# A change to a kernel

A Trainium2 kernel in Tile for eight cores. Each change is traced through the code before it is run; then its result is given, and at the end why.

## The inputs

From the reference program:

~~~python
D_MODEL = 1024
BATCH = 1
SEQ = 512
DEPTH = 1
GRID_W = 64
CTX_LEN = 256
F_GROUP_W = 128
F_WIDTH = D_MODEL // 2
F_GROUPS = F_WIDTH // F_GROUP_W
D_INNER = (3 * D_MODEL) // 2
SSD_HEAD_DIM = 64
SSD_HEADS = D_INNER // SSD_HEAD_DIM
SSD_GROUPS = 4
D_STATE = 128
CONV_W = 3
CHUNK = 128
CONV_CH = D_INNER + 2 * SSD_GROUPS * D_STATE
N_BRANCH = 2
P_IN = F_WIDTH + D_INNER + CONV_CH + 2 * SSD_HEADS + N_BRANCH * D_MODEL
N_EXPERTS = 16
EC_FACTOR = 2
EXPERT_FF = D_MODEL
N_MOD = 6
RMS_EPS = 1e-6
kernel_name = "hybrid_fnet_ssd_ec_moe_dit_block"
_drawn_inputs = setup_float32
def setup_float32(seed: int = 0) -> dict:
    key = jax.random.key(0)
    ks = jax.random.split(key, 32)
    nrm = lambda k, shape, s: jax.random.normal(k, shape, jnp.float32) * s
    L = DEPTH
    dt0 = jnp.exp(jax.random.uniform(ks[12], (L, 2, SSD_HEADS), jnp.float32, np.log(1e-3), np.log(1e-1)))
    return {
        'x': nrm(ks[0], (BATCH, SEQ, D_MODEL), 1.0),
        'c': nrm(ks[1], (BATCH, D_MODEL), 1.0),
        'ctx': nrm(ks[2], (BATCH, CTX_LEN, D_MODEL), 1.0),
        'c_ctx': nrm(ks[3], (D_MODEL,), 1.0),
        'w_mod': nrm(ks[4], (L, D_MODEL, N_MOD * D_MODEL), 0.5 * D_MODEL ** -0.5),
        'b_mod': nrm(ks[5], (L, N_MOD * D_MODEL), 0.02),
        'norm_mix_pre': 1.0 + nrm(ks[6], (L, D_MODEL), 0.05),
        'norm_mix_post': 1.0 + nrm(ks[7], (L, D_MODEL), 0.05),
        'norm_ffn_pre': 1.0 + nrm(ks[8], (L, D_MODEL), 0.05),
        'norm_ffn_post': 1.0 + nrm(ks[9], (L, D_MODEL), 0.05),
        'w_in': nrm(ks[10], (L, D_MODEL, P_IN), D_MODEL ** -0.5),
        'conv_w': nrm(ks[11], (L, CONV_W, CONV_CH), CONV_W ** -0.5),
        'conv_b': nrm(ks[13], (L, CONV_CH), 0.02),
        'dt_bias': dt0 + jnp.log(-jnp.expm1(-dt0)),
        'a_log': jnp.log(jax.random.uniform(ks[14], (L, 2, SSD_HEADS), jnp.float32, 1.0, 16.0)),
        'd_skip': 1.0 + nrm(ks[15], (L, SSD_HEADS), 0.1),
        'ssd_norm': 1.0 + nrm(ks[16], (L, D_INNER), 0.05),
        'w_fourier': nrm(ks[17], (L, F_WIDTH, D_MODEL), F_WIDTH ** -0.5),
        'w_ssd_out': nrm(ks[18], (L, D_INNER, D_MODEL), D_INNER ** -0.5),
        'b_gate': nrm(ks[19], (L, N_BRANCH, D_MODEL), 0.1),
        'w_out': nrm(ks[20], (L, D_MODEL, D_MODEL), D_MODEL ** -0.5),
        'w_router': nrm(ks[21], (L, D_MODEL, N_EXPERTS), D_MODEL ** -0.5),
        'w_e_gate': nrm(ks[22], (L, N_EXPERTS, D_MODEL, EXPERT_FF), D_MODEL ** -0.5),
        'w_e_up': nrm(ks[23], (L, N_EXPERTS, D_MODEL, EXPERT_FF), D_MODEL ** -0.5),
        'w_e_down': nrm(ks[24], (L, N_EXPERTS, EXPERT_FF, D_MODEL), EXPERT_FF ** -0.5),
    }
def setup_float32(seed=0):
    import zlib
    import numpy as np
    out = dict(_drawn_inputs(seed))
    spreads = {}
    factors = {'c_ctx': 2.756, 'norm_ffn_post': 3.822}
    for name, (base, spread) in spreads.items():
        noise = np.random.default_rng([zlib.crc32(name.encode()), seed]).standard_normal(out[name].shape)
        drawn = base * np.exp(spread * noise) if base else spread * noise
        out[name] = __import__('jax').numpy.asarray(drawn.astype(out[name].dtype))
    for name, factor in factors.items():
        out[name] = (out[name] * factor).astype(out[name].dtype)
    return out
def setup_inputs():
    return {k: jnp.asarray(v).astype(jnp.bfloat16) for k, v in setup_float32(0).items()}
~~~

## The kernel

This version passes the check below. Parts that the changes do not touch are left out, as marked.

~~~python
import ml_dtypes
import numpy as np
import concourse.bass as bass
from concourse import mybir
from concourse.libnrt import PhysicalAddress, get_dma_mask_from_physical, logical_to_physical_core_id
F32 = mybir.dt.float32
F16 = mybir.dt.float16
BF = mybir.dt.bfloat16
ALU = mybir.AluOpType
ACTF = mybir.ActivationFunctionType
AX = mybir.AxisListType
ALL8 = (("core_a", "core_b", "hbm"))
GROUPS = [list(range(8))]
EPS = 1e-6
def input_shard_spec():
    return {
        "w_e_gate": (None, ALL8, None, None),
        "w_e_up": (None, ALL8, None, None),
        "w_e_down": (None, ALL8, None, None),
    }
def _consts():
    bf = ml_dtypes.bfloat16
# ... lines 23 to 31 left out
    io = np.tile(np.arange(64)[None, :], (128, 2))
# ... lines 33 to 42 left out
    for r in range(8):
        h = slice(64 * (r % 2), 64 * (r % 2) + 64)
        fch[r] = np.concatenate([cc[:, h], sc[:, h], -cc[:, h], -sc[:, h], cc[:, h]], axis=1)
    sel = np.zeros((8, 80, 128), bf)
# ... lines 47 to 54 left out
def kernel(tc, ins, outs):
    E_ = mybir.EngineType
    with tc.manual_schedule(engines={E_.PE, E_.Activation, E_.DVE, E_.SP}):
        _kernel(tc, ins, outs)
def _kernel(tc, ins, outs):
    E_ = mybir.EngineType
    nc = tc.nc
    out = outs[0]
    idb_n, tri_n, ch_n, seq_n, fch_n, sel_n, own_n, f32_n = _consts()
    idb_d = nc.inline_tensor(idb_n, name="idbc")
    tri_d = nc.inline_tensor(tri_n, name="tric")
    ch_d = nc.inline_tensor(ch_n, name="chc")
    seq_d = nc.inline_tensor(seq_n, name="seqc")
    fch_d = nc.inline_tensor(fch_n, name="fchc")
    sel_d = nc.inline_tensor(sel_n, name="selc")
    own_d = nc.inline_tensor(own_n, name="ownc")
    f32_d = nc.inline_tensor(f32_n, name="f32c")
    sy, ac, ve, gp, pe = nc.sync, nc.scalar, nc.vector, nc.gpsimd, nc.tensor
    with (
        tc.tile_pool(name="big", bufs=1) as bigp,
        tc.tile_pool(name="sb", bufs=1) as sb,
        tc.tile_pool(name="ps", bufs=1, space=bass.MemoryType.PSUM) as psp,
    ):
        slot = dict(
            xin="A", t1a="B", t1b="C", wmod="D", hT="E", win="F", scr="G", scr2="H", cv1="I",
            cv2="A", ws0="B", ws1="C", wo="D", gate0="G", up0="F", gate1="E", HF="H", down0="C",
            up1="A", down1="B", YE="I",
        )
        def big(name, shape, dt=BF):
            return bigp.tile(shape, dt, name=name, tag="big" + slot[name])
        cur = [sb]
        def T(name, shape, dt=F32, tag=None):
            return cur[0].tile(shape, dt, name=name, tag=tag or name)
        def P0(name, shape, dt=F32):
            return sb.tile(shape, dt, name=name, tag=name)
        def Wt(name, shape, dt=F32):
            return cur[0].tile(shape, dt, name=name, tag="w", bufs=7)
        def PS(name, shape, dt=F32, tag="pp", bufs=4):
            return psp.tile(shape, dt, name=name, tag=tag, bufs=bufs)
        def SM(name, shape, dt=F32):
            return psp.tile(shape, dt, name=name, tag="sm", bufs=2)
        def mm(o, l, r, start=True, stop=True, **kw):
            return pe.matmul(o, l, r, start=start, stop=stop, skip_group_check=True, **kw)
        def warm(n, x4=None):
            p = PS("warm", [128, 512], tag="yA", bufs=1)
            for _ in range(n):
                mm(p[:], IDB, x4 if x4 is not None else xo[:])
        def rpow(dst, src, scale=1.0):
            ac.activation(dst, src, ACTF.Ln, bias=epst[:, 0:1], scale=scale)
            ac.activation(dst, dst, ACTF.Exp, scale=-0.5)
        def exch(stream, moves, **kw):
            kind = kw.get("kind", "repeat")
            with tc.collective(replica_groups=GROUPS, shared_outs=[m[0] for m in moves], sems=len(moves), stream=stream) as cc:
                for sem, (d, s_, pat) in zip(cc.sems, moves):
                    cc.remote_dma_broadcast_einops(d, s_, remote_sem=sem, **{kind: pat})
                for sem, (d, s_, pat) in zip(cc.sems, moves):
                    cc.wait_inc(sem, 16, acquire=[d])
        ac.preload_act_table_set("natural_log_exp_and_others")
        epst = T("epst", [128, 1], F32)
        gp.memset(epst[:], EPS)
        xin = big("xin", [128, 6, 1024])
        t1s = [big("t1a", [128, 4, 768], F32), big("t1b", [128, 4, 768], F32)]
# ... lines 117 to 120 left out
        scr2 = big("scr2", [128, 8192], F16)
        cv1 = big("cv1", [128, 4096], F32)
        seqt = scr2[:, 0:1024].rearrange("p (a b c) -> p a b c", a=2, b=4)
        dU = scr2[:, 4096:7168].rearrange("p (d h c t) -> p d h c t", d=2, h=3, c=4)
        pvA = T("pvA", [128, 128], BF)
        cvr = T("cvr", [5, 512], BF)
        bgr = T("bgr", [2, 128], BF)
        gp.memset(cvr[:], 0.0)
        idb = T("idb", [128, 256], BF)
        trt = T("trt", [128, 768], F16)
# ... lines 131 to 133 left out
        wm0 = wmod[:, 0:2048].rearrange("p (k n) -> p k n", k=8)
        wm1 = wmod[:, 2048:6144].rearrange("p (k n) -> p k n", k=8)
        xr = ins["x"][0].rearrange("(t p) d -> p t d", p=128)
        WM = ins["w_mod"][0].rearrange("(k p) n -> p k n", p=128)
        W = ins["w_in"][0].rearrange("(k p) n -> p k n", p=128)
# ... lines 139 to 156 left out
        dso = T("dso", [128, 3], BF)
        pg_ = gp.partition_id()
        gg_ = pg_ // 2
        cw = ins["conv_w"][0]
        cbv = ins["conv_b"][:, :]
        for lo, n, o in ((0, 192, pg_ * 192), (256, 128, gg_ * 128 + 1536), (384, 128, gg_ * 128 + 2048)):
            gp.dma_start(cvr[0:3, lo : lo + n], cw[:, bass.ds(o, n)])
            gp.dma_start(cvr[3:4, lo : lo + n], cbv[:, bass.ds(o, n)])
        gp.dma_start(cvr[4:5, 0:128], ins["ssd_norm"][:, bass.ds(pg_ * 192 + 64, 128)])
        gp.dma_start(cvr[4:5, 192:256], ins["ssd_norm"][:, bass.ds(pg_ * 192, 64)])
        sy.dma_start(wdt[:].rearrange("p k a b -> p k (a b)"), W[:, :, 4608:4656])
        fch = T("fch", [128, 320], F16)
# ... lines 169 to 172 left out
        G = T("G", [128, 8, 2, 64], F32)
        YF = T("YF", [128, 8, 2, 64], F16)
        SSQ = T("SSQ", [128, 8, 64], F32)
        IDB, O15 = idb[:, 0:128], idb[:, 128:256]
        U, L, SL, SU, ONE, IDH = [trt[:, 128 * i : 128 * i + 128] for i in range(6)]
        PE0, PE1, BLK = [cht[:, 128 * i : 128 * i + 128] for i in range(3)]
        JQ = cht[:, 384:448]
        IOTA = cht[:, 448:576]
        S2 = cht[0:64, 576:608]
        IDF = f32t[:, 0:128]
        HSUM = f32t[:, 128:256]
        SLOT = f32t[:, 256:257]
        early = tc.tile_pool(name="early", bufs=1)
# ... lines 186 to 188 left out
        ac.activation(sil[:], cTb[:], ACTF.Exp, scale=-1.0)
        ve.tensor_scalar(sil[:], sil[:], 1.0, None, ALU.add)
        ve.reciprocal(sil[:], sil[:])
        ve.tensor_tensor(sil[:], sil[:], cTb[:], ALU.mult)
        cs4 = T("cs4", [128, 8, 4], F16)
        silv = sil[:].rearrange("p c k -> p k c")
        ve.tensor_copy(cs4[:, :, 0:2], silv)
        ve.tensor_tensor(cs4[:, :, 2:4], silv, cs4[:, :, 0:2], ALU.subtract)
        ss = T("ss", [128, 6], F32)
        ss1 = T("ss1", [128, 1], F32)
# ... lines 199 to 201 left out
        def sq(t):
            if t == 1:
                ve.tensor_tensor_reduce(scr[:, 1024:2048], xin[:, t, :], xin[:, t, :], 1.0, 0.0, ALU.mult, ALU.add, ss1[:])
                ac.copy(ss[:, 1:2], ss1[:])
                return
            ac.activation(scr[:, 0:1024], xin[:, t, :], ACTF.Square, accum_out=ss[:, t : t + 1])
        def tr(t):
            px = PS("hpx", [128, 8, 128], BF)
            for k in range(8):
                pe.transpose(px[:, k, :], xin[:, t, 128 * k : 128 * k + 128], IDB)
            pxs[t] = px
# ... lines 213 to 232 left out
        scale(1, between=3)
        mp = PS("modps", [128, 2, 4], tag="yA", bufs=1)
        for b in range(2):
            for k in range(8):
                mm(mp[:, b, :], wm0[:, k, 128 * b : 128 * b + 128], cs4[:, k, :], start=(k == 0), stop=(k == 7))
        mloc = T("mloc", [128, 2, 2], F32)
        mlo = T("mlo", [128, 2, 2], F32)
        ve.tensor_copy(mlo[:], mp[:, :, 2:4])
        ve.tensor_tensor(mloc[:], mp[:, :, 0:2], mlo[:], ALU.add)
        mall = P0("mall", [128, 8, 4], F32)
        exch("x0", [(mall[:], mloc[:].rearrange("p a b -> p (a b)"), "R p f -> S p R f")])
        ve.tensor_copy(win[0:1, 0, 0:1], mloc[0:1, 0, 0:1])
        sy.dma_start(win[:, :, 0:192], W[:, :, bass.ds(ps_ * 192 + 2048, 192)])
# ... lines 246 to 251 left out
        sy.dma_start(dso[:], ins["d_skip"][0][bass.ds(ps_ * 3, 3)].partition_broadcast(128))
        sy.dma_start(wm1, WM[:, :, bass.ds(ps_ * 512 + 2048, 512)])
        sy.dma_start(bgr[:], ins["b_gate"][0].rearrange("a (b c) -> (a b) c", c=128)[bass.ds(ps_ * 2, 2), :])
        sy.dma_start(win[:, :, 768:1024], W[:, :, bass.ds(ps_ * 256 + 4656, 256)])
# ... lines 256 to 264 left out
        for t in (2, 3):
            tr(t)
        pv = P0("pv", [128, 128], F32)
        p_ = PS("pvps", [128, 80], BF, tag="yB", bufs=1)
        pe.transpose(p_[:], pvA[0:80, :], IDB[0:80, 0:80])
        ve.tensor_copy(pv[:, 0:80], p_[:])
# ... lines 271 to 275 left out
        rpow(rs[:, 4:6], ss[:, 4:6], scale=1.0 / 1024)
        mods = P0("mods", [128, 48, 2], F32)
        ve.tensor_tensor(mods[:, 0:16, :], mall[:].rearrange("p r (b c) -> p (r b) c", c=2), pv[:, 0:16].unsqueeze(2).to_broadcast([128, 16, 2]), ALU.add)
        gx = P0("gx", [128, 8, 2], F32)
        ve.tensor_scalar(gx[:], mods[:, 8:16, :], 1.0, None, ALU.add)
        ve.tensor_tensor(gx[:], gx[:], pv[:, 48:56].unsqueeze(2).to_broadcast([128, 8, 2]), ALU.mult)
        CX, XX = (512, 768), (0, 512)
        cx, xx = slice(512, 768), slice(0, 512)
        wdo = T("wdo", [128, 8, 2, 3], BF)
        ve.tensor_copy(wdo[:], wdt[:, :, :, bass.ds(pid_v * 3, 3)])
        pvb = P0("pvb", [128, 24], F32)
        p2_ = PS("pvps2", [128, 24], BF, tag="yB", bufs=1)
        for i in range(4):
            pe.transpose(p2_[:, 6 * i : 6 * i + 5], cvr[:, 128 * i : 128 * i + 128], IDB[0:5, 0:5])
        warm(6, xin[:, 5, 0:512])
        def affine(k, r, i, onv):
            src = t1s[k // 4][:, k % 4, :]
            if onv:
                ve.tensor_scalar(hT[:, k, r], src[:, r], gx[:, k, i : i + 1], mods[:, k, i : i + 1], ALU.mult, ALU.add)
            else:
                ac.activation(hT[:, k, r], src[:, r], ACTF.Identity, bias=mods[:, k, i : i + 1], scale=gx[:, k, i : i + 1])
        for k in range(8):
            affine(k, xx, 0, k % 3 != 1)
        for i in range(4):
            ve.tensor_copy(pvb[:, 6 * i : 6 * i + 5], p2_[:, 6 * i : 6 * i + 5])
        for t in (4, 5):
            scale(t)
        def proj(blks, rng, tags=None):
            os_ = [PS("prj", [128, 512], tag=t, bufs=4 if t == "pp" else 1) for t in (tags or ["pp"] * len(blks))]
            n = rng[1] - rng[0]
            for k in range(8):
                for o, blk in zip(os_, blks):
                    mm(o[:, 0:n], win[:, k, 128 * blk : 128 * blk + 128], hT[:, k, rng[0] : rng[1]], start=(k == 0), stop=(k == 7))
            return os_
        def conv_a(o, j, np_, n, a_):
            P = slice(0, np_)
            ac.activation(a_, o[P, 0:n], ACTF.Identity, bias=pvb[P, 6 * j + 3 : 6 * j + 4], scale=pvb[P, 6 * j + 1 : 6 * j + 2])
        def conv_v(o, j, np_, nrow, rl, a_):
            P = slice(0, np_)
            w = lambda k: pvb[P, 6 * j + k : 6 * j + k + 1]
            av_ = a_.rearrange("p (r l) -> p r l", r=nrow)
            ov = o[P, 0 : nrow * rl].rearrange("p (r l) -> p r l", r=nrow)
            ve.scalar_tensor_tensor(av_[:, :, 1:rl], ov[:, :, 0 : rl - 1], w(0), av_[:, :, 1:rl], ALU.mult, ALU.add)
            ve.scalar_tensor_tensor(av_[:, :, 0 : rl - 1], ov[:, :, 1:rl], w(2), av_[:, :, 0 : rl - 1], ALU.mult, ALU.add)
        cv2 = big("cv2", [128, 4096], F32)
        aB, a0, a1 = cv1[:, 0:768], cv1[:, 768:1536], cv1[0:64, 1536:2304]
        aC, sz12 = cv1[:, 2304:2816], cv1[:, 2816:3328]
        sz0 = cv1[64:128, 3328:3840]
        z0p = cv2[64:128, 2048:2560]
        gT = cv2[:, 0:1024].rearrange("p (a q) -> p a q", a=2)
        szw12, szw0 = cv2[:, 1024:1536], cv2[64:128, 1536:2048]
        bT = T("bT", [128, 768], F16)
        cTt = T("cTt", [128, 512], F16)
        xs0 = T("xs0", [128, 768], F16)
        xs1 = T("xs1", [64, 768], F16)
        uT = T("uT", [128, 512], F16)
        dtp = T("dt", [128, 6, 6], F32)
        dtr = T("dtr", [128, 6, 6], F32)
        dte = T("dte", [128, 6, 6], F32)
        dt = dtp
        dtA = T("dtA", [128, 6, 6], F32)
        dth = T("dth", [128, 6, 6], F16)
        dtf = T("dtf", [128, 6, 6], F16)
        av = T("av", [128, 6], F32)
        dI = T("dI", [128, 3, 128], F16)
        def dtmm(t0, t1):
            dp = SM("dtps", [128, 4, 6])
            for t in range(t0, t1):
                for k in range(8):
                    mm(dp[:, t - t0, :], hT[:, k, 128 * t : 128 * t + 128], wdo[:, k, :, :].rearrange("p a b -> p (a b)"), start=(k == 0), stop=(k == 7))
            return dp
        def dtraw(dp, t0, t1):
            n = t1 - t0
            ve.tensor_tensor(dtr[:, t0:t1], dp[:, 0:n], dbo[:].rearrange("p a b -> p (a b)").unsqueeze(1).to_broadcast([128, n, 6]), ALU.add)
        def softp(t0, t1):
            ts = slice(t0, t1)
            ac.activation(dte[:, ts], dtr[:, ts], ACTF.Abs)
            ac.activation(dte[:, ts], dte[:, ts], ACTF.Exp, scale=-1.0)
            ac.activation(dte[:, ts], dte[:, ts], ACTF.Ln, bias=1.0)
        def dtfin(t0, t1):
            ts = slice(t0, t1)
            ve.scalar_tensor_tensor(dt[:, ts], dtr[:, ts], 0.0, dte[:, ts], ALU.max, ALU.add)
            ve.scalar_tensor_tensor(dtA[:, ts], dt[:, ts], -1.0, av[:].unsqueeze(1).to_broadcast([128, t1 - t0, 6]), ALU.mult, ALU.mult)
            ve.tensor_scalar(dth[:, ts], dtA[:, ts], -30000.0, None, ALU.max)
            ve.tensor_copy(dtf[:, ts], dt[:, ts])
# ... lines 361 to 366 left out
        for k in (0, 2):
            affine(k, cx, 1, False)
        conv_a(oB, 2, 128, 512, aB[:, xx])
        dtraw(dpx, 0, 4)
        softp(0, 4)
        dtfin(0, 4)
        for k in (4, 6):
            affine(k, cx, 1, False)
        conv_v(oB, 2, 128, 8, 64, aB[:, xx])
        conv_a(o0, 0, 128, 512, a0[:, xx])
        ac.copy(z0p, o1[64:128, :])
        conv_a(o1, 1, 64, 512, a1[:, xx])
        dpc = dtmm(4, 6)
        (oBc,) = proj((4,), CX, ["yA"])
        (o0c,) = proj((0,), CX, ["yB"])
        (oC,) = proj((5,), XX)
        (o1c,) = proj((1,), CX)
# ... lines 384 to 386 left out
        for d, tri in ((0, U), (1, L)):
            gp.tensor_tensor(
                dU[:, d],
                tri.unsqueeze(1).unsqueeze(1).to_broadcast([128, 3, 4, 128]),
# ... lines 391 to 395 left out
        E = scr[:, 3072:4608].rearrange("p (h t) -> p h t", h=3)
        Mm = scr[:, 4608:6144].rearrange("p (h t) -> p h t", h=3)
        WW = scr[:, 6144:7680].rearrange("p (h t) -> p h t", h=3)
        W2 = T("W2", [128, 3, 512], F16)
        for d, (tri, dst) in enumerate(((U, WW), (L, W2[:]))):
            gp.tensor_tensor(
                dst.rearrange("p h (c t) -> p h c t", c=4),
                tri.unsqueeze(1).unsqueeze(1).to_broadcast([128, 3, 4, 128]),
# ... lines 404 to 409 left out
        conv_a(o0c, 0, 128, 256, a0[:, cx])
        conv_a(oC, 3, 128, 512, aC)
        conv_v(o1, 1, 64, 8, 64, a1[:, xx])
        conv_v(oBc, 2, 128, 1, 256, aB[:, cx])
        conv_v(o0c, 0, 128, 1, 256, a0[:, cx])
        conv_a(o1c, 1, 64, 256, a1[:, cx])
        conv_v(oC, 3, 128, 8, 64, aC)
        conv_v(o1c, 1, 64, 1, 256, a1[:, cx])
        cumx = SM("cum", [128, 60])
        cum = cumx[:, 0:36].rearrange("p (a t h) -> p a t h", a=2, t=6)
        for q, (mat, d) in enumerate([(SL, 0), (SU, 1)]):
            v = slice(3 * d, 3 * d + 3)
            mm(cum[:, q], mat, dth[:, :, v], start=True, stop=False)
            tt, ts = (4, 5) if d == 0 else (5, 4)
            mm(cum[:, q, tt], ONE, dth[:, ts, v], start=False, stop=True)
        mm(cumx[:, 36:60].rearrange("p (d h c) -> p d h c", d=2, h=3), ONE, dthc)
        wstx = T("wst", [128, 60], F32)
# ... lines 427 to 433 left out
        ac.activation(xs1[:], a1, ACTF.Silu)
        ac.activation(cTt[:], aC, ACTF.Silu)
        (o2,) = proj((2,), XX, ["yA"])
        (o3,) = proj((3,), XX, ["yB"])
        ac.activation(sz12, o2[:], ACTF.Silu)
        ac.activation(sz0, z0p, ACTF.Silu)
        bgp = SM("bgp", [128, 2], BF)
        pe.transpose(bgp[:], bgr[:], IDB[0:2, 0:2])
        bgc = P0("bgc", [128, 2], F32)
        ac.preload_act_table_set("exp_and_others")
        for h in range(3):
# ... lines 445 to 448 left out
        def tok(t):
            ts = slice(128 * t, 128 * t + 128)
            pt = PS("tps", [128, 320], F16)
            pe.transpose(pt[:, 0:128], bT[:, ts], IDH)
            pe.transpose(pt[:, 128:256], xs0[:, ts], IDH)
            pe.transpose(pt[:, 256:320], xs1[:, ts], IDH[0:64, 0:64])
            ve.tensor_copy(bx[:, t, :], pt[:])
        xw = T("xw", [128, 6, 2, 192], F16)
        def weigh(t0, t1, d, eng):
            eng.tensor_tensor(
                xw[:, t0:t1, d, :].rearrange("p t (h c) -> p t h c", h=3),
                xtok[:, t0:t1, :].rearrange("p t (h c) -> p t h c", h=3),
                wst[:, d, t0:t1, :].unsqueeze(3).to_broadcast([128, t1 - t0, 3, 64]),
                ALU.mult,
            )
        fl = "p c t -> p (c t)"
        def table(d, h):
            ab = SM("abc", [128, 512])
            if d < 2:
                mm(ab[:], ONE, dU[:, d, h].rearrange(fl))
                ac.activation(eA[:, d, h, :], ab[:], ACTF.Exp)
            else:
                mm(ab[:], SL, dU[:, 0, h].rearrange(fl), start=True, stop=False)
                mm(ab[:], SU, dU[:, 1, h].rearrange(fl), start=False, stop=True)
                ac.activation(E[:, h, :], ab[:], ACTF.Exp)
        gp.tensor_tensor(WW, WW, W2[:], ALU.add)
        table(0, 0)
        table(0, 1)
        ac.copy(uT[:], o3[:])
        tok(4)
        tok(5)
        weigh(4, 6, 0, ve)
        weigh(4, 6, 1, ve)
        for t in range(4):
            tok(t)
        table(0, 2)
        h0 = PS("h0", [128, 384])
        for i, t in enumerate((4, 5)):
            mm(h0[:], btok[:, t, :], xw[:, t].rearrange("p d c -> p (d c)"), start=(i == 0), stop=(i == 1))
        H = T("H", [128, 2, 4, 192], F16)
        ac.copy(H[:, 0, 0, :], h0[:, 0:192])
        ac.copy(H[:, 1, 3, :], h0[:, 192:384])
        pq = T("pq", [128, 4, 128], F16)
        pqp = SM("pqp", [128, 4, 128])
        for b in range(4):
            for t in range(4):
                w_ = 64 * (-t * b % 4)
                mm(pqp[:, b, :], uT[:, 128 * t : 128 * t + 128], fch[:, w_ : w_ + 128], start=(b == 0 and t == 0), stop=(t == 3))
        table(2, 0)
        mpx = PS("mpx", [128, 20], tag="yB", bufs=1)
        mp2 = mpx[:, 0:16].rearrange("p (a b) -> p a b", a=4)
        for b in range(4):
            for k in range(8):
                mm(mp2[:, b, :], wm1[:, k, 128 * b : 128 * b + 128], cs4[:, k, :], start=(k == 0), stop=(k == 7))
        weigh(0, 4, 0, ve)
        weigh(0, 4, 1, ve)
        ve.tensor_tensor(eA[:, 0], eA[:, 0], cTt[:].unsqueeze(1).to_broadcast([128, 3, 512]), ALU.mult)
        ml2 = T("ml2", [128, 4], F32)
        ml2b = T("ml2b", [128, 4], F32)
        ve.tensor_copy(ml2b[:], mp2[:, :, 2])
        ve.tensor_tensor(ml2[:], mp2[:, :, 0], ml2b[:], ALU.add)
        mall2 = P0("mall2", [128, 8, 4], F32)
        exch("x0b", [(mall2[:], ml2[:], "R p f -> S p R f")])
        sps_ = {}
        sbk = {}
        for c in (3, 0, 1, 2):
            sp_ = PS("stt", [128, 384])
            mm(sp_[:], btok[:, c, :], xw[:, c].rearrange("p d c -> p (d c)"))
            sps_[c] = sp_
        ac.copy(pq[:], pqp[:])
        for c in (3, 1, 2):
            sbk[c] = T("sbk%d" % c, [128, 192], F32)
            ac.copy(sbk[c][:], sps_[c][:, 192:384])
        table(2, 1)
        table(2, 2)
        cbp = PS("cbp", [128, 512], tag="yA", bufs=1)
        for c in range(4):
            cs_ = slice(128 * c, 128 * c + 128)
            mm(cbp[:, cs_], bT[:, cs_], cTt[:, cs_])
        cbs = scr[:, 7680:8192]
        ac.copy(cbs, cbp[:])
        table(1, 0)
        table(1, 1)
        yB = PS("yB", [128, 512], tag="yB", bufs=1)
        fp = yB[0:64, :]
        for b in range(4):
            fb = fp[:, 128 * b : 128 * b + 128]
            mm(fb, pq[:, b, 0:64], seqt[:, 0, b, :], start=(b == 0), stop=False)
            mm(fb, pq[:, b, 64:128], seqt[:, 1, b, :], start=False, stop=(b == 3))
        table(1, 2)
        yf = T("yf", [128, 2, 512], F16)
        ac.copy(yf[0:64, 1, :].rearrange("p (u b) -> p u b", b=4), fp.rearrange("p (b u) -> p u b", b=4))
        htm = T("htm", [128, 3, 64], F32)
        for i in range(3):
            c = 3 - i
            for h in range(3):
                hs = slice(64 * h, 64 * h + 64)
                ve.scalar_tensor_tensor(H[:, 0, i + 1, hs], H[:, 0, i, hs], dec[:, 0, h, i : i + 1], sps_[i][:, hs], ALU.mult, ALU.add)
            gp.tensor_tensor(htm[:], H[:, 1, c, :].rearrange("p (h k) -> p h k", h=3), dec[:, 1, :, c : c + 1].to_broadcast([128, 3, 64]), ALU.mult)
            gp.tensor_tensor(H[:, 1, c - 1, :], htm[:].rearrange("p h k -> p (h k)"), sbk[c][:], ALU.add)
        ve.tensor_tensor(E, E, WW, ALU.mult)
        ve.tensor_tensor(Mm, E, cbs.unsqueeze(1).to_broadcast([128, 3, 512]), ALU.mult)
        ve.tensor_tensor(eA[:, 1], eA[:, 1], cTt[:].unsqueeze(1).to_broadcast([128, 3, 512]), ALU.mult)
        ve.tensor_scalar(szw12, sz12, pvb[:, 4:5], None, ALU.mult)
        ve.tensor_scalar(szw0, sz0, pvb[64:128, 10:11], None, ALU.mult)
        yA = PS("yA", [128, 512], tag="yA", bufs=1)
        def yo(c, h):
            cs_ = slice(128 * c, 128 * c + 128)
            return (yB[64:128, cs_], yA[0:64, cs_], yA[64:128, cs_])[h]
        def yhead(heads):
            for h in heads:
                hs = slice(64 * h, 64 * h + 64)
                for c in range(4):
                    cs_ = slice(128 * c, 128 * c + 128)
                    mm(yo(c, h), xtok[:, c, hs], Mm[:, h, cs_], start=(c == 0), stop=False)
                    mm(yo(c, h), xtok[:, c, hs], dI[:, h, :], start=False, stop=False)
        def yoff(heads):
            for h in heads:
                hs = slice(64 * h, 64 * h + 64)
                for c in (1, 2, 0, 3):
                    cs_ = slice(128 * c, 128 * c + 128)
                    mm(yo(c, h), H[:, 0, c, hs], eA[:, 0, h, cs_], start=False, stop=False)
                    mm(yo(c, h), H[:, 1, c, hs], eA[:, 1, h, cs_], start=False, stop=True)
        o6 = PS("prj", [128, 512])
        def gate_mm(o, blk, k0, k1):
            for k in range(k0, k1):
                mm(o[:], win[:, k, 128 * blk : 128 * blk + 128], hT[:, k, 0:512], start=(k == 0), stop=(k == 7))
        gate_mm(o6, 6, 0, 3)
        yhead((1, 2))
        yoff((1, 2))
        yhead((0,))
        yoff((0,))
        gate_mm(o6, 6, 3, 8)
        ve.tensor_tensor(yf[:, 0, :], yA[:], szw12, ALU.mult)
        ve.tensor_tensor(yf[64:128, 1, :], yB[64:128, :], szw0, ALU.mult)
        exch("x1", [(YF[:], yf[:], "R p a (S q) -> S p R a q")], kind="rearrange")
        ws = [big("ws0", [128, 8, 1024]), big("ws1", [128, 8, 1024])]
        wo_ = big("wo", [128, 8, 1024])
        so = ins["w_ssd_out"][0].rearrange("(r c) n -> c r n", c=192)
        for h in range(2):
            hr = slice(4 * h, 4 * h + 4)
            sy.dma_start(ws[0][:, hr], so[64:192, hr])
        sy.dma_start(ws[1][0:64], ins["w_fourier"][0].rearrange("(r c) n -> c r n", c=64))
        sy.dma_start(ws[1][64:128], so[0:64])
        def wl(w_, src, gate, *rows):
            for k0, k1 in rows:
                if gate is not None:
                    ve.tensor_copy(w_[0:1, k0, 0:1], gate)
                sy.dma_start(w_[:, k0:k1, :], src[:, k0:k1, :])
        kp = lambda a: a.rearrange("(k p) n -> p k n", p=128)
        wos = kp(ins["w_out"][0])
        wsrc = lambda nm, e: kp(ins["w_e_" + nm][0, e])
        wl(wo_, wos, None, (0, 4), (4, 6))
        wl(wo_, wos, yf[64:65, 1, 0:1], (6, 8))
        wg = [big("gate0", [128, 8, 1024])]
        wl(wg[0], wsrc("gate", 0), yf[64:65, 1, 0:1], (0, 2), (2, 4))
        y2 = T("y2", [128, 2, 512], BF)
        ve.tensor_tensor(y2[:, 0, :], yA[:], sz12, ALU.mult)
        ve.tensor_tensor(y2[64:128, 1, :], yB[64:128, :], sz0, ALU.mult)
        ac.activation(y2[:, 0, :], y2[:, 0, :], ACTF.Square)
        ac.activation(gT[:, 0, :], o6[:], ACTF.Tanh, bias=bgc[:, 0:1], scale=0.5)
        gp.tensor_scalar(gT[:, 0, :], gT[:, 0, :], 0.5, 0.5, ALU.mult, ALU.add)
        ac.activation(y2[64:128, 1, :], y2[64:128, 1, :], ACTF.Square)
        o7 = PS("prj", [128, 512])
        gate_mm(o7, 7, 0, 8)
        ac.activation(gT[:, 1, :], o7[:], ACTF.Tanh, bias=bgc[:, 1:2], scale=0.5)
        gp.tensor_scalar(gT[:, 1, :], gT[:, 1, :], 0.5, 0.5, ALU.mult, ALU.add)
        sqp = PS("sqp", [128, 512])
        mm(sqp[:], O15, y2[:, 0, :], start=True, stop=False)
        mm(sqp[:], O15[64:128, :], y2[64:128, 1, :], start=False, stop=True)
        exch("xg", [(G[:], gT, "R p a (S q) -> S p R a q")], kind="rearrange")
        fps = PS("fps", [128, 8, 64], tag="yB", bufs=1)
        for n in range(8):
            ns = slice(128 * n, 128 * n + 128)
            for r in range(8):
                mm(fps[:, n, :], ws[1][0:64, r, ns], YF[0:64, r, 1, :], start=(n == 0 and r == 0), stop=(r == 7))
        ssq = T("ssq", [128, 512], F32)
        ac.copy(ssq[:], sqp[:])
        ac.preload_act_table_set("natural_log_exp_and_others")
        exch("x1b", [(SSQ[:], ssq[:], "R p (S q) -> S p R q")], kind="rearrange")
        gc = P0("gc", [128, 4, 8], F32)
        ve.tensor_tensor(mods[:, 16:48, 0], mall2[:].rearrange("p r b -> p (r b)"), pv[:, 16:48], ALU.add)
        ve.tensor_tensor(gc[:, 0], mods[:, 16:24, 0], pv[:, 56:64], ALU.mult)
        ve.tensor_scalar(gc[:, 1], mods[:, 32:40, 0], 1.0, None, ALU.add)
        ve.tensor_tensor(gc[:, 1], gc[:, 1], pv[:, 64:72], ALU.mult)
        ve.tensor_copy(gc[:, 2], mods[:, 24:32, 0])
        ve.tensor_tensor(gc[:, 3], mods[:, 40:48, 0], pv[:, 72:80], ALU.mult)
        gch = P0("gch", [128, 2, 32], F16)
        gcf = gc[:].rearrange("p g k -> p (g k)")
        ve.tensor_copy(gch[:, 0, :], gcf)
        ve.tensor_tensor(gch[:, 1, :], gcf, gch[:, 0, :], ALU.subtract)
        wu = [big("up0", [128, 8, 1024])]
        wg.append(big("gate1", [128, 8, 1024]))
        gate1 = ssq[0:1, 0:1]
        wl(wg[0], wsrc("gate", 0), gate1, (4, 8))
        wl(wu[0], wsrc("up", 0), gate1, (0, 4), (4, 8))
        wl(wg[1], wsrc("gate", 1), gate1, (0, 2), (2, 4))
        early.__exit__(None, None, None)
        late = tc.tile_pool(name="late", bufs=1, reuse_waits="tile")
        cur[0] = late.__enter__()
        sps = [PS("spsA", [128, 4, 64], tag="yA", bufs=1), PS("spsB", [128, 4, 64])]
        for a in range(2):
            for n in range(4):
                ns = slice(512 * a + 128 * n, 512 * a + 128 * n + 128)
                for r in range(8):
                    mm(sps[a][:, n, :], ws[0][:, r, ns], YF[:, r, 0, :], start=(n == 0 and r == 0), stop=False)
            for n in range(4):
                ns = slice(512 * a + 128 * n, 512 * a + 128 * n + 128)
                for r in range(8):
                    mm(sps[a][:, n, :], ws[1][64:128, r, ns], YF[64:128, r, 1, :], start=False, stop=(r == 7))
            if a == 0:
                gtp = SM("gtp", [64, 128], F16)
                pe.transpose(gtp[:], gch[:].rearrange("p a b -> p (a b)"), IDH)
                gtr = P0("gtr", [64, 128], F16)
                ac.copy(gtr[:], gtp[:])
        rss = P0("rss", [128, 64], F32)
        ve.tensor_reduce(rss[:], SSQ[:].rearrange("p r q -> p q r"), axis=AX.X, op=ALU.add)
        rpow(rss[:], rss[:])
        GB = T("GB", [128, 4, 512], F32)
        def gain_rows(g):
            gbp = PS("gbp", [128, 4, 128])
            for k in range(8):
                j = k // 4
                i = 8 * g + k
                mm(gbp[64 * j : 64 * j + 64, k % 4, :], S2[:, i : i + 1].to_broadcast([64, 64]), gtr[:])
            ac.copy(GB[:, g, :], gbp[:].rearrange("p a b -> p (a b)"))
        Gv = G[:].rearrange("p r a q -> p (r a) q")
        gr = Wt("gr", [128, 8, 64], F32)
        m1 = Wt("m1", [128, 8, 64], F32)
        m2 = Wt("m2", [128, 8, 64], F32)
        mg = Wt("mg", [128, 8, 64], F16)
        ve.tensor_tensor(m2[:], fps[:], Gv[:, 0:8, :], ALU.mult)
        for a in range(2):
            ks = slice(4 * a, 4 * a + 4)
            ve.tensor_tensor(gr[:, ks], Gv[:, 8 + 4 * a : 12 + 4 * a, :], rss[:].unsqueeze(1).to_broadcast([128, 4, 64]), ALU.mult)
        xps = PS("xps", [128, 512])
        gain_rows(0)
        for a in range(2):
            ks = slice(4 * a, 4 * a + 4)
            ve.tensor_tensor(m1[:, ks], sps[a][:], gr[:, ks], ALU.mult)
            ve.tensor_tensor(mg[:, ks], m1[:, ks], m2[:, ks], ALU.add)
            for k in range(4 * a, 4 * a + 4):
                for j in range(2):
                    mm(xps[64 * j : 64 * j + 64, :], mg[:, k, :], wo_[:, k, 512 * j : 512 * j + 512], start=(k == 0), stop=(k == 7))
        def rownorm(src, nm, mid=None):
            sqj = cur[0].tile([128, 512], BF, name="sqj" + nm, tag="sqj", bufs=2)
            s_ = T("ssr" + nm, [128, 1], F32)
            ac.activation(sqj[:], src, ACTF.Square, accum_out=s_[:])
            if mid is not None:
                mid()
            p = SM("nps", [128, 1])
            mm(p[:], HSUM, s_[:])
            r_ = T("rsr" + nm, [128, 1], F32)
            rpow(r_[:], p[:])
            return r_
# ... lines 704 to 707 left out
        h1t = T("h1t", [128, 512], F32)
        ve.scalar_tensor_tensor(h1t[:], tx[:], r1[:, 0:1], xo[:], ALU.mult, ALU.add)
        th = Wt("th", [128, 512], F32)
        h2 = Wt("h2", [128, 512], F32)
        r2 = rownorm(h1t[:], "2")
        ve.tensor_tensor(th[:], h1t[:], GB[:, 1, :], ALU.mult)
        ve.scalar_tensor_tensor(h2[:], th[:], r2[:, 0:1], GB[:, 2, :], ALU.mult, ALU.add)
        h2h = T("h2h", [128, 512], F16)
        h2l = T("h2l", [128, 512], F16)
        ac.copy(h2h[:], h2[:])
        wl(wg[1], wsrc("gate", 1), h2h[0:1, 0:1], (4, 6))
        ve.tensor_tensor(h2l[:], h2[:], h2h[:], ALU.subtract)
        h2T = T("h2T", [128, 2, 4, 128], F16)
        htp = [PS("htp", [128, 4, 128], F16), PS("htp", [128, 4, 128], F16)]
        for a, hs_ in enumerate((h2h, h2l)):
            for c in range(4):
# ... lines 724 to 742 left out
        e3 = T("e3", [64, 96], BF)
        gp.memset(e3[:], 0.0)
        er = T("er", [64, 2, 16], F32)
        ve.tensor_copy(e3[:, 0:16], ex[0:64, :])
# ... lines 747 to 754 left out
        HF = big("HF", [128, 8192], F16)
        H2 = HF[:, 0:4096].rearrange("p (r f) -> p r f", r=8)
        AF = T("AF", [80, 8, 64], BF)
        AD = T("AD", [128, 8, 16], F32)
        exch("x2a", [(AF[:], afl[:], "R p f -> S p R f"), (AD[:], ex[:], "R p f -> S p R f")])
        wl(wg[1], wsrc("gate", 1), afl[0:1, 0:1], (6, 8))
        wu.append(big("up1", [128, 8, 1024]))
        wl(wu[1], wsrc("up", 1), afl[0:1, 0:1], (0, 4), (4, 6))
        exch("x2", [(H2, h2h[:], "R p f -> S p R f")])
        abp = [PS("abp", [128, 512]), PS("abp", [128, 512])]
        for a in abp:
            mm(a[:], selt[:], AF[:].rearrange("p a b -> p (a b)"))
# ... lines 767 to 773 left out
        rk2 = T("rk2", [128, 4], F32)
        jk = HF[:, 4096:6144].bitcast(BF).rearrange("p (r f) -> p r f", r=4)
        jk2 = HF[:, 6144:8192].bitcast(BF).rearrange("p (r f) -> p r f", r=4)
        for r in range(4):
            ve.tensor_scalar(jk[:, r], abp[0][:], atk[:, r : r + 1], 0.0, ALU.is_gt, ALU.add, accum_out=rk[:, r : r + 1])
        for r in range(4):
            ac.activation(jk2[:, r], abp[1][:], ACTF.Sign, bias=ntk[:, r : r + 1], accum_out=rk2[:, r : r + 1])
        ac.preload_act_table_set("silu_and_others")
        rkh = T("rkh", [128, 8], F16)
        ve.tensor_copy(rkh[:, 0:4], rk[:])
        ve.tensor_scalar(rkh[:, 4:8], rk2[:], 0.5, 255.5, ALU.mult, ALU.add)
        gate3 = rkh[0:1, 0:1]
        wl(wu[1], wsrc("up", 1), gate3, (6, 8))
        wd = [big("down0", [128, 8, 1024]), big("down1", [128, 8, 1024])]
        for e in range(2):
            for c in (slice(0, 512), slice(512, 1024)):
                ve.tensor_copy(wd[e][0:1, 0, c.start : c.start + 1], gate3)
                sy.dma_start(wd[e][:, :, c], wsrc("down", e)[:, :, c])
        RK = T("RK", [128, 8, 8], F16)
        exch("x3", [(RK[:], rkh[:], "R p f -> S p R f")])
        rdp = SM("rdp", [128, 2, 8])
        mm(rdp[:, 0, :], PE0, rkh[:])
# ... lines 796 to 799 left out
        D = T("D", [128, 8, 2, 64], F16)
        iov = IOTA.rearrange("p (e s) -> p e s", e=2).unsqueeze(1)
        for r0, r1_ in ((0, 4), (4, 8)):
# ... lines 803 to 807 left out
            )
        xe = [PS("xe0", [128, 4, 128]), PS("xe1", [128, 4, 128])]
        for r in range(8):
            for k in range(4):
                for j in range(2):
                    js = slice(64 * j, 64 * j + 64)
                    mm(xe[j][:, k, :], H2[js, r, 128 * k : 128 * k + 128], D[js, r].rearrange("p e s -> p (e s)"), start=(k == 0 and r == 0), stop=(r == 7))
        xT = T("xT", [128, 8, 128], F16)
        ve.tensor_copy(xT[:, 0:4, :], xe[0][:])
        ac.copy(xT[:, 4:8, :], xe[1][:])
        ath = T("ath", [128, 8], F16)
        gp.tensor_copy(ath[:], atk[:])
        adp = SM("adp", [128, 2])
        atm = T("atm", [128, 8, 2], F16)
        gp.memset(atm[:], 0.0)
        gp.tensor_copy(atm[0:64, :, 0], ath[0:64, :])
        gp.tensor_copy(atm[64:128, :, 1], ath[64:128, :])
        rko = T("rko", [128, 8], F32)
        rkm = T("rkm", [128, 8, 8], F32)
        ve.tensor_tensor(rkm[:], RK[:], ownt[:].unsqueeze(1).to_broadcast([128, 8, 8]), ALU.mult)
        ve.tensor_reduce(rko[:], rkm[:], axis=AX.X, op=ALU.add)
        lr = Wt("lr", [128, 8, 128], F16)
        gp.tensor_tensor(lr[:], BLK.unsqueeze(1).to_broadcast([128, 8, 128]), rko[:].unsqueeze(2).to_broadcast([128, 8, 128]), ALU.mult)
        ye = T("ye", [128, 1024], BF)
        YE = big("YE", [128, 8, 1024])
        def up_proj(w_, e):
            p = PS("pgu", [128, 8, 64])
            for f in range(8):
                for k in range(8):
                    mm(p[:, f, :], w_[e][:, k, 128 * f : 128 * f + 128], xT[:, k, 64 * e : 64 * e + 64], start=(k == 0), stop=(k == 7))
            return p
        def hidden(pg, pu, e):
            sg = Wt("sg%d" % e, [128, 8, 64], F32)
            ac.activation(sg[:], pg[:], ACTF.Silu)
            hd = T("hd%d" % e, [128, 8, 64], BF)
            ve.tensor_tensor(hd[:], sg[:], pu[:], ALU.mult)
            return hd
# ... lines 845 to 858 left out
        def down(e, h):
            yt = PS("yt", [128, 4, 64])
            for c in range(4):
                for k in range(8):
                    mm(yt[:, c, :], wd[e][:, k, 512 * h + 128 * c : 512 * h + 128 * c + 128], hds[e][:, k, :], start=(k == 0), stop=(k == 7))
            b = T("ytb%d%d" % (e, h), [128, 4, 64], BF)
            (ac.copy if h == 0 else ve.tensor_copy)(b[:], yt[:])
            ytb[e, h] = b
# ... lines 867 to 902 left out
        FO = HF[:, 4096:8192].bitcast(BF).rearrange("p (r f) -> p r f", r=8)
# ... lines 904 to 922 left out
~~~

## The check

Each version is built for the chip and then run in the instruction-level simulator with its race detector on. The run must end, and the outputs must be finite and agree with the reference within bounds. A version can fail by a data race, a semaphore race, a deadlock, NaN or inf, wrong values, a read of memory that it has not written, or a refusal by the build. The simulator fills memory that was never written with NaN and refuses most reads of bytes that still belong to an earlier tile. Tile gives a tile its slot at its first write; tiles of one tag take their slots in the order in which the code first writes them, while other ready work may be reordered; a deadlock over slots is found when the kernel is built.

## Change 1, to the kernel above

~~~diff
--- before.py
+++ after.py
@@ -77,8 +77,8 @@
     ):
         slot = dict(
             xin="A", t1a="B", t1b="C", wmod="D", hT="E", win="F", scr="G", scr2="H", cv1="I",
-            cv2="A", ws0="B", ws1="C", wo="D", gate0="G", up0="F", gate1="E", HF="H", down0="C",
-            up1="A", down1="B", YE="I",
+            cv2="A", ws0="B", ws1="C", wo="D", gate0="I", up0="F", gate1="E", HF="H", down0="C",
+            up1="A", down1="B", YE="G",
         )
         def big(name, shape, dt=BF):
             return bigp.tile(shape, dt, name=name, tag="big" + slot[name])
@@ -495,20 +495,9 @@
                 w_ = 64 * (-t * b % 4)
                 mm(pqp[:, b, :], uT[:, 128 * t : 128 * t + 128], fch[:, w_ : w_ + 128], start=(b == 0 and t == 0), stop=(t == 3))
         table(2, 0)
-        mpx = PS("mpx", [128, 20], tag="yB", bufs=1)
-        mp2 = mpx[:, 0:16].rearrange("p (a b) -> p a b", a=4)
-        for b in range(4):
-            for k in range(8):
-                mm(mp2[:, b, :], wm1[:, k, 128 * b : 128 * b + 128], cs4[:, k, :], start=(k == 0), stop=(k == 7))
         weigh(0, 4, 0, ve)
         weigh(0, 4, 1, ve)
         ve.tensor_tensor(eA[:, 0], eA[:, 0], cTt[:].unsqueeze(1).to_broadcast([128, 3, 512]), ALU.mult)
-        ml2 = T("ml2", [128, 4], F32)
-        ml2b = T("ml2b", [128, 4], F32)
-        ve.tensor_copy(ml2b[:], mp2[:, :, 2])
-        ve.tensor_tensor(ml2[:], mp2[:, :, 0], ml2b[:], ALU.add)
-        mall2 = P0("mall2", [128, 8, 4], F32)
-        exch("x0b", [(mall2[:], ml2[:], "R p f -> S p R f")])
         sps_ = {}
         sbk = {}
         for c in (3, 0, 1, 2):
@@ -546,11 +535,11 @@
                 ve.scalar_tensor_tensor(H[:, 0, i + 1, hs], H[:, 0, i, hs], dec[:, 0, h, i : i + 1], sps_[i][:, hs], ALU.mult, ALU.add)
             gp.tensor_tensor(htm[:], H[:, 1, c, :].rearrange("p (h k) -> p h k", h=3), dec[:, 1, :, c : c + 1].to_broadcast([128, 3, 64]), ALU.mult)
             gp.tensor_tensor(H[:, 1, c - 1, :], htm[:].rearrange("p h k -> p (h k)"), sbk[c][:], ALU.add)
+        gp.tensor_scalar(szw12, sz12, pvb[:, 4:5], None, ALU.mult)
+        gp.tensor_scalar(szw0, sz0, pvb[64:128, 10:11], None, ALU.mult)
         ve.tensor_tensor(E, E, WW, ALU.mult)
         ve.tensor_tensor(Mm, E, cbs.unsqueeze(1).to_broadcast([128, 3, 512]), ALU.mult)
         ve.tensor_tensor(eA[:, 1], eA[:, 1], cTt[:].unsqueeze(1).to_broadcast([128, 3, 512]), ALU.mult)
-        ve.tensor_scalar(szw12, sz12, pvb[:, 4:5], None, ALU.mult)
-        ve.tensor_scalar(szw0, sz0, pvb[64:128, 10:11], None, ALU.mult)
         yA = PS("yA", [128, 512], tag="yA", bufs=1)
         def yo(c, h):
             cs_ = slice(128 * c, 128 * c + 128)
@@ -573,12 +562,22 @@
         def gate_mm(o, blk, k0, k1):
             for k in range(k0, k1):
                 mm(o[:], win[:, k, 128 * blk : 128 * blk + 128], hT[:, k, 0:512], start=(k == 0), stop=(k == 7))
-        gate_mm(o6, 6, 0, 3)
+        mpx = PS("mpx", [128, 20])
+        mp2 = mpx[:, 0:16].rearrange("p (a b) -> p a b", a=4)
+        for b in range(4):
+            for k in range(8):
+                mm(mp2[:, b, :], wm1[:, k, 128 * b : 128 * b + 128], cs4[:, k, :], start=(k == 0), stop=(k == 7))
         yhead((1, 2))
         yoff((1, 2))
         yhead((0,))
         yoff((0,))
-        gate_mm(o6, 6, 3, 8)
+        gate_mm(o6, 6, 0, 8)
+        ml2 = T("ml2", [128, 4], F32)
+        ml2b = T("ml2b", [128, 4], F32)
+        ve.tensor_copy(ml2b[:], mp2[:, :, 2])
+        ve.tensor_tensor(ml2[:], mp2[:, :, 0], ml2b[:], ALU.add)
+        mall2 = P0("mall2", [128, 8, 4], F32)
+        exch("x0b", [(mall2[:], ml2[:], "R p f -> S p R f")])
         ve.tensor_tensor(yf[:, 0, :], yA[:], szw12, ALU.mult)
         ve.tensor_tensor(yf[64:128, 1, :], yB[64:128, :], szw0, ALU.mult)
         exch("x1", [(YF[:], yf[:], "R p a (S q) -> S p R a q")], kind="rearrange")
@@ -598,10 +597,10 @@
         kp = lambda a: a.rearrange("(k p) n -> p k n", p=128)
         wos = kp(ins["w_out"][0])
         wsrc = lambda nm, e: kp(ins["w_e_" + nm][0, e])
-        wl(wo_, wos, None, (0, 4), (4, 6))
-        wl(wo_, wos, yf[64:65, 1, 0:1], (6, 8))
+        wl(wo_, wos, None, (0, 4), (4, 8))
         wg = [big("gate0", [128, 8, 1024])]
-        wl(wg[0], wsrc("gate", 0), yf[64:65, 1, 0:1], (0, 2), (2, 4))
+        wl(wg[0], wsrc("gate", 0), None, (0, 1))
+        wl(wg[0], wsrc("gate", 0), yf[64:65, 1, 0:1], (1, 4))
         y2 = T("y2", [128, 2, 512], BF)
         ve.tensor_tensor(y2[:, 0, :], yA[:], sz12, ALU.mult)
         ve.tensor_tensor(y2[64:128, 1, :], yB[64:128, :], sz0, ALU.mult)
@@ -618,10 +617,12 @@
         mm(sqp[:], O15[64:128, :], y2[64:128, 1, :], start=False, stop=True)
         exch("xg", [(G[:], gT, "R p a (S q) -> S p R a q")], kind="rearrange")
         fps = PS("fps", [128, 8, 64], tag="yB", bufs=1)
+        sps = [PS("spsA", [128, 4, 64], tag="yA", bufs=1), PS("spsB", [128, 4, 64])]
         for n in range(8):
             ns = slice(128 * n, 128 * n + 128)
             for r in range(8):
                 mm(fps[:, n, :], ws[1][0:64, r, ns], YF[0:64, r, 1, :], start=(n == 0 and r == 0), stop=(r == 7))
+                mm(sps[n // 4][:, n % 4, :], ws[1][64:128, r, ns], YF[64:128, r, 1, :], start=(n % 4 == 0 and r == 0), stop=False)
         ssq = T("ssq", [128, 512], F32)
         ac.copy(ssq[:], sqp[:])
         ac.preload_act_table_set("natural_log_exp_and_others")
@@ -646,16 +647,11 @@
         early.__exit__(None, None, None)
         late = tc.tile_pool(name="late", bufs=1, reuse_waits="tile")
         cur[0] = late.__enter__()
-        sps = [PS("spsA", [128, 4, 64], tag="yA", bufs=1), PS("spsB", [128, 4, 64])]
         for a in range(2):
             for n in range(4):
                 ns = slice(512 * a + 128 * n, 512 * a + 128 * n + 128)
                 for r in range(8):
-                    mm(sps[a][:, n, :], ws[0][:, r, ns], YF[:, r, 0, :], start=(n == 0 and r == 0), stop=False)
-            for n in range(4):
-                ns = slice(512 * a + 128 * n, 512 * a + 128 * n + 128)
-                for r in range(8):
-                    mm(sps[a][:, n, :], ws[1][64:128, r, ns], YF[64:128, r, 1, :], start=False, stop=(r == 7))
+                    mm(sps[a][:, n, :], ws[0][:, r, ns], YF[:, r, 0, :], start=False, stop=(r == 7))
             if a == 0:
                 gtp = SM("gtp", [64, 128], F16)
                 pe.transpose(gtp[:], gch[:].rearrange("p a b -> p (a b)"), IDH)
~~~

### Trace

1. The diff in order.
 - Slot map: `gate0` moves from tag bigG to bigI, and `YE` from bigI to bigG.
 - The block with `mpx`, `ml2`, `ml2b`, `mall2` and stream "x0b" leaves its place after `table(2, 0)`, where `mpx` had tag yB.
 - `szw12` and `szw0` move from the DVE to GpSimd and are issued earlier.
 - `mpx` is now in tag pp, ahead of `yhead`. `gate_mm(o6, 6, ...)` becomes one run of 0 to 8. `ml2` and "x0b" come after it.
 - `wo_` loads rows (0,4),(4,8) with no gate. `gate0` loads (0,1) with no gate, then (1,4) with the gate `yf[64:65, 1, 0:1]`.
 - `sps` is created early. Its `ws[1][64:128]` part is interleaved with `fps`, and its `ws[0]` part now ends the groups.

2. Operands of the GpSimd hunk. `szw12` is `cv2[:, 1024:1536]`, `sz12` is `cv1[:, 2816:3328]`, and `pvb` comes from pool `sb`. All three are SBUF, so the PSUM ban on GpSimd is not touched. `szw0`, `sz0` and `pvb[64:128, 10:11]` all start at partition 64. The Silu writes of `sz12` and `sz0` stand earlier, and `pvb` is filled before them. The neighbours on GpSimd are the `htm`/`H` products, which touch other bytes. The multiplies into `yf` read the results across engines, and Tile adds those waits. This hunk is legal.

3. PSUM slots. The tags are pp 4, sm 2, yA 1 and yB 1, which makes eight banks. The pp tiles in first-write order are `h0`, four `stt`, `mpx`, `o6`, `o7`, `sqp`, `spsB`, `gbp`, `xps`. Does `mpx` find a slot before `yhead`? It is the sixth tile from `h0`, so with four slots it likely follows the release of the second, the `stt` of c=3. That tile's reader is the copy into `sbk[3]`. In `scalar_tensor_tensor`, `sps_[i]` covers i = 0, 1, 2 only, so no later reader holds it. `o6` then likely follows `stt` of c=0, which is read by the i=0 trip before the E product. `spsB` comes four tiles after `mpx`, whose readers are the two `ml2` instructions ahead of it. Those banks turn over without a cycle.

4. Accumulation in `mpx`. Each b has its own start at k=0. The start for b=1 clears the written-bits of the bank but leaves the data of b=0, which is already complete. The columns 4b to 4b+3 are disjoint, so all four sums survive. `o6` is in another bank. `cs4` is still live, and so is `wm1`, because `wo` (bigD) is written only later. `mall2` is first read at `mods[:, 16:48, 0]`, after "x0b". Values hold.

5. Accumulation in `sps`. At n=0, r=0 a start clears the bank of `spsA`. For n=1 to 3 there is no start, so the first write overwrites where the bits are clear. At n=4, r=0 the bank of `spsB` is started, and n=7, r=7 is the last trip. The later `ws[0]` matmuls add with `start=False` and have stop at r=7. `fps` is in the yB bank and is not cleared by them. `spsA` takes yA's slot after the `y2` product, which is the last reader of `yA` and stands earlier. The same 16 products per block are summed, only in another order.

6. Tag bigI. Its tiles are now `cv1`, then `gate0`. Each is 16 KiB per partition (4096 × 4 and 8 × 1024 × 2), so space does not grow. With bufs=1, `gate0` can take the slot only when every accessor of `cv1` is through. Which are the last readers of `cv1`? `sz12` and `sz0` are views of it. The GpSimd products read them early, but two more readers remain:
 `ve.tensor_tensor(y2[:, 0, :], yA[:], sz12, ALU.mult)`
 `ve.tensor_tensor(y2[64:128, 1, :], yB[64:128, :], sz0, ALU.mult)`
 Both are on the DVE, and both are written after the first two `wl` calls on `wg[0]`.

7. First writes of `gate0`, by hand. The first `wl` has gate None and rows (0,1), so SP issues a DMA into `gate0[:, 0:1, :]`. That DMA needs slot bigI, hence both `y2` products. The second `wl` has rows (1,4), so k0 = 1, and it issues `ve.tensor_copy(w_[0:1, 1, 0:1], gate)` on the DVE. That copy writes `gate0` and needs the same slot.

8. Can the DVE run the `y2` products before that copy? The kernel opens `tc.manual_schedule(engines={E_.PE, E_.Activation, E_.DVE, E_.SP})`, which names the DVE, so its instructions keep the written order. The Trainium skill states that the VectorE queue is strict FIFO. In written order the DVE has the `yf` products, the copy into `gate0`, then `y2[:, 0, :]` and `y2[64:128, 1, :]`. The copy waits for the release of `cv1`, the release waits for the `y2` products, and they stand behind the copy. That closes a cycle. Would the SP DMA alone break it by taking the slot first? No, because it waits for the same release.

9. Did the earlier map have this cycle? There `gate0` followed `scr` in bigG. The last readers of `scr` are `eA` in `yoff` and `Mm` in `yhead`, plus `E`, `WW` and `cbs` before them, all ahead of the `wl` calls. So the cycle arises from the slot swap alone.

10. `YE` in bigG follows `scr`, whose printed readers are long finished. `wo_` rows 4 to 8 without a gate still wait for the release of `wmod`, whose last printed reader is the `mpx` group on the PE. Neither adds a fault.

11. Weighing. Accumulation, bank turnover, GpSimd operands and the moved exchange all hold on the printed lines. The one fault is the slot cycle on bigI. It does not depend on timing and would be met while slots are assigned, before any run. The only reservation is whether the manual schedule really keeps the DVE in written order. The forecast is a deadlock found at the build, with the `tensor_copy` into `gate0` waiting on `cv1` readers queued behind it.

Verdict before the run: it deadlocks (chance of passing: 4 in 100).

### Result

The version deadlocked.

~~~text
concourse.bass_interp.DeadlockException: Deadlock detected!
Tile gate0_847 (needed by I-849, InstTensorCopy from kernel.py::595) is waiting for a slot of tag 'bigI' of pool 'big' (bufs=1); all of that tag's slots are held by cv1_116.
If the tiles on a line above must be live at the same time, raise bufs= for their tag or give some of them another tag.
Core 0, ins I-850, InstDMACopy from kernel.py::596 deadlocked waiting for instruction I-849, InstTensorCopy from kernel.py::595 to complete in instruction I-850
Core 0, ins I-850, InstDMACopy from kernel.py::596 deadlocked waiting for instruction I-848, InstDMACopy from kernel.py::596 to start in instruction I-850
Core 0, ins I-852, InstTensorTensor from kernel.py::605 deadlocked waiting for instruction I-849, InstTensorCopy from kernel.py::595 to start in instruction I-852
Core 0, ins I-853, InstTensorTensor from kernel.py::606 deadlocked waiting for instruction I-852, InstTensorTensor from kernel.py::605 to start in instruction I-853
Core 0, ins I-854, InstActivation from kernel.py::607 deadlocked waiting for instruction I-852, InstTensorTensor from kernel.py::605 to complete in instruction I-854
Core 0, ins I-855, InstActivation from kernel.py::608 deadlocked waiting for instruction I-854, InstActivation from kernel.py::607 to start in instruction I-855
Core 0, ins I-856, InstTensorScalarPtr from kernel.py::609 deadlocked waiting for instruction I-855, InstActivation from kernel.py::608 to complete in instruction I-856
Core 0, ins I-857, InstActivation from kernel.py::610 deadlocked waiting for instruction I-853, InstTensorTensor from kernel.py::606 to complete in instruction I-857
Core 0, ins I-857, InstActivation from kernel.py::610 deadlocked waiting for instruction I-855, InstActivation from kernel.py::608 to start in instruction I-857
Core 0, ins I-867, InstActivation from kernel.py::613 deadlocked waiting for instru
~~~

## Trying a fix

Steps 6 to 8 found it: I-849 is the DVE copy into gate0_847, cv1_116 holds bigI, and I-852 and I-853 are the y2 products reading sz12 and sz0. The message is cut after I-867. The repair puts both readers before `gate0`'s first write, keeping the new slots.

~~~diff
--- before.py
+++ after.py
@@ -599,10 +599,10 @@
         wsrc = lambda nm, e: kp(ins["w_e_" + nm][0, e])
         wl(wo_, wos, None, (0, 4), (4, 8))
+        y2 = T("y2", [128, 2, 512], BF)
+        ve.tensor_tensor(y2[:, 0, :], yA[:], sz12, ALU.mult)
+        ve.tensor_tensor(y2[64:128, 1, :], yB[64:128, :], sz0, ALU.mult)
         wg = [big("gate0", [128, 8, 1024])]
         wl(wg[0], wsrc("gate", 0), None, (0, 1))
         wl(wg[0], wsrc("gate", 0), yf[64:65, 1, 0:1], (1, 4))
-        y2 = T("y2", [128, 2, 512], BF)
-        ve.tensor_tensor(y2[:, 0, :], yA[:], sz12, ALU.mult)
-        ve.tensor_tensor(y2[64:128, 1, :], yB[64:128, :], sz0, ALU.mult)
         ac.activation(y2[:, 0, :], y2[:, 0, :], ACTF.Square)
         ac.activation(gT[:, 0, :], o6[:], ACTF.Tanh, bias=bgc[:, 0:1], scale=0.5)
~~~

Both last printed readers of cv1 now precede the SP DMA and the DVE copy, so bigI is released without needing anything behind them. The products need only yA, yB, sz12 and sz0, all produced earlier. No tile, size or PSUM order changes. The remaining risks are an unprinted later reader of cv1 or scr, and a fault in the moved sps or x0b parts that the deadlock hid; both look small. Chance of passing: 88 in 100.

The patched version passed the check.

The pass confirms that with both `y2` products ahead of `wg[0]` the build can order every tile of bigI; the patched version was not run on a chip. The patch cures the cycle and keeps every part of the change. It gives up no overlap that the change allowed: with `gate0` in bigI, no load of it can start before those products finish, wherever they are written. On the printed lines, putting `gate0` back in bigG would also remove this cycle, at the cost of the slot swap; that was not run. The moved `sps` and x0b hunks passed only together with the rest.

## Why change 1 failed

The deciding rule comes from the code and the message: with `bufs=1` a tile waits for every accessor of its predecessor, views under other names included, while the DVE keeps its written order. A reader of the old tile that stands behind a write of the new one on that engine can therefore never run.

Before the change `gate0` followed `scr` in bigG, whose printed readers all stand before the `wl` calls. The next tile of bigI was then `YE`, first written long after the `y2` products.

On a chip. The build stops while the instructions are being ordered, so no program exists and nothing reaches a chip.

On a chip. The build stops while the instructions are being ordered, so no program exists and nothing reaches a chip.

The trace in hindsight. The cause was reached. Steps 6 to 8 decided it, and they hold.

Recounting agrees: `cv1` and `gate0` are 16384 bytes per partition each, `mpx` is the sixth pp tile from `h0`, and each `sps` block sums 16 products.

Step 8 took the DVE order from `manual_schedule` and the engine's FIFO queue, and step 11 kept that as a reservation; the message's wait of the first `y2` product on the start of the copy settles it. Steps 9 and 10 rest on printed readers, with some lines left out. The patched version's pass supports the closures in steps 2 to 5, since it keeps those edits, but it tests none of them alone.

To carry over. When a tile is moved to another tag with one slot, list every later reader of the previous tile, including named views of it, and check that none has to wait for a write of the new tile, whether by its place behind that write in the kept order of one engine or through a chain of waits over other engines.
